# A change to a kernel

A Trainium2 kernel in raw Bass for eight cores. Each change is traced through the code before it is run; then its result is given, and at the end why.

## The inputs

From the reference program:

~~~python
D_MODEL = 1024
BATCH = 8
SEQ = 4096
DEPTH = 2
MLSTM_HEADS = 4
MLSTM_HEAD_DIM = D_MODEL // 8
MLSTM_WIDTH = MLSTM_HEADS * MLSTM_HEAD_DIM
MLSTM_CHUNK = 64
MLA_HEADS = 4
MLA_NOPE_DIM = D_MODEL // 8
MLA_ROPE_DIM = 64
MLA_V_DIM = D_MODEL // 8
MLA_Q_LORA = D_MODEL // 4
MLA_KV_LORA = D_MODEL // 8
MLA_WIDTH = MLA_HEADS * MLA_V_DIM
ROPE_THETA = 10000.0
ATTN_BLOCK = 128
POOL_WINDOWS = (2, 4, 8, 16)
POOL_GROUPS = len(POOL_WINDOWS)
POOL_GROUP_DIM = D_MODEL // POOL_GROUPS
FFN_DIM = ((8 * D_MODEL // 3 + 127) // 128) * 128
CONV_WIDTH = 3
LN_EPS = 1e-5
RMS_EPS = 1e-6
DEEPNORM_ALPHA = (2 * DEPTH) ** 0.25
DEEPNORM_BETA = (8 * DEPTH) ** -0.25
N_EVEN = (DEPTH + 1) // 2
N_ODD = DEPTH // 2
IN_SIZES = (MLSTM_WIDTH, MLSTM_WIDTH, MLSTM_WIDTH, MLSTM_WIDTH, MLSTM_HEADS, MLSTM_HEADS,
            MLA_Q_LORA, MLA_KV_LORA, MLA_ROPE_DIM)
IN_COLS = sum(IN_SIZES)
def setup_inputs(seed: int = 0) -> dict:
    key = jax.random.key(seed)
    ks = jax.random.split(key, 24)
    f32 = jnp.float32
    def nrm(k, shape, scale):
        return jax.random.normal(k, shape, f32) * scale
    x = jax.random.normal(ks[0], (BATCH, SEQ, D_MODEL), f32)
    positions = (jnp.arange(SEQ, dtype=jnp.int32)[None, :]
                 + jax.random.randint(ks[1], (BATCH, 1), 0, 1024, dtype=jnp.int32))
    v_lo = 2 * MLSTM_WIDTH
    even_w_in = nrm(ks[2], (N_EVEN, D_MODEL, IN_COLS), D_MODEL ** -0.5)
    even_w_in = even_w_in.at[..., v_lo:v_lo + MLSTM_WIDTH].multiply(DEEPNORM_BETA)
    even_b_igate = -2.0 + nrm(ks[3], (N_EVEN, MLSTM_HEADS), 0.1)
    even_b_fgate = jnp.linspace(3.0, 6.0, MLSTM_HEADS, dtype=f32)[None] + nrm(ks[4], (N_EVEN, MLSTM_HEADS), 0.1)
    even_mlstm_norm = 1.0 + nrm(ks[5], (N_EVEN, MLSTM_WIDTH), 0.05)
    even_q_norm = 1.0 + nrm(ks[6], (N_EVEN, MLA_Q_LORA), 0.05)
    even_kv_norm = 1.0 + nrm(ks[7], (N_EVEN, MLA_KV_LORA), 0.05)
    even_w_uq = nrm(ks[8], (N_EVEN, MLA_Q_LORA, MLA_HEADS * (MLA_NOPE_DIM + MLA_ROPE_DIM)), MLA_Q_LORA ** -0.5)
    w_ukv = nrm(ks[9], (N_EVEN, MLA_KV_LORA, MLA_HEADS, MLA_NOPE_DIM + MLA_V_DIM), MLA_KV_LORA ** -0.5)
    even_w_ukv = w_ukv.at[..., MLA_NOPE_DIM:].multiply(DEEPNORM_BETA).reshape(N_EVEN, MLA_KV_LORA, -1)
    even_w_out = nrm(ks[10], (N_EVEN, MLSTM_WIDTH + MLA_WIDTH, D_MODEL), DEEPNORM_BETA * (MLSTM_WIDTH + MLA_WIDTH) ** -0.5)
    odd_pool_w = nrm(ks[11], (N_ODD, POOL_GROUPS, POOL_GROUP_DIM, POOL_GROUP_DIM), DEEPNORM_BETA * POOL_GROUP_DIM ** -0.5)
    odd_layer_scale = 1.0 + nrm(ks[12], (N_ODD, D_MODEL), 0.1)
    ffn_w_up = nrm(ks[13], (DEPTH, D_MODEL, 2 * FFN_DIM), DEEPNORM_BETA * D_MODEL ** -0.5)
    ffn_conv_w = nrm(ks[14], (DEPTH, CONV_WIDTH, 2 * FFN_DIM), CONV_WIDTH ** -0.5)
    ffn_conv_b = nrm(ks[15], (DEPTH, 2 * FFN_DIM), 0.02)
    ffn_w_down = nrm(ks[16], (DEPTH, FFN_DIM, D_MODEL), DEEPNORM_BETA * FFN_DIM ** -0.5)
    ln_mix_g = 1.0 + nrm(ks[17], (DEPTH, D_MODEL), 0.05)
    ln_mix_b = nrm(ks[18], (DEPTH, D_MODEL), 0.02)
    ln_ffn_g = 1.0 + nrm(ks[19], (DEPTH, D_MODEL), 0.05)
    ln_ffn_b = nrm(ks[20], (DEPTH, D_MODEL), 0.02)
    return {"x": x, "positions": positions,
            "even_w_in": even_w_in, "even_b_igate": even_b_igate, "even_b_fgate": even_b_fgate,
            "even_mlstm_norm": even_mlstm_norm, "even_q_norm": even_q_norm, "even_kv_norm": even_kv_norm,
            "even_w_uq": even_w_uq, "even_w_ukv": even_w_ukv, "even_w_out": even_w_out,
            "odd_pool_w": odd_pool_w, "odd_layer_scale": odd_layer_scale,
            "ffn_w_up": ffn_w_up, "ffn_conv_w": ffn_conv_w, "ffn_conv_b": ffn_conv_b, "ffn_w_down": ffn_w_down,
            "ln_mix_g": ln_mix_g, "ln_mix_b": ln_mix_b, "ln_ffn_g": ln_ffn_g, "ln_ffn_b": ln_ffn_b}
~~~

## The kernel

This version passes the check below. Parts that the changes do not touch are left out, as marked.

~~~python
import numpy as np
import concourse.bass as bass
import concourse.mybir as mybir
from concourse.bass_utils import run_bass_kernel_spmd
F32 = mybir.dt.float32
BF16 = mybir.dt.bfloat16
I32 = mybir.dt.int32
ALU = mybir.AluOpType
AF = mybir.ActivationFunctionType
AX = mybir.AxisListType
D = 1024
S = 4096
FF = 2816
NT = S // 128
ALPHA = float((2 * 2) ** 0.25)
LN_EPS = 1e-5
RMS_EPS = 1e-6
ARENA_LO, ARENA_HI = 16512, 229344
SIZE = {F32: 4, BF16: 2, I32: 4}
PI = float(np.pi)
NWIN = 2696
ATT_SCALE = float(192 ** -0.5)
LNK = float(np.log(128 ** -0.5))
WIN = (2, 4, 8, 16)
CH = 1024
class Arena:
    def __init__(self, nc):
        self.nc = nc
        self.off = ARENA_LO
        self.n = 0
    def alloc(self, name, shape, dtype):
        nb = SIZE[dtype]
        for k in shape[1:]:
            nb *= k
        off = (self.off + 31) // 32 * 32
        assert off + nb <= ARENA_HI, ("SBUF overflow", name, off, nb)
        self.off = off + nb
        self.n += 1
        return self.nc.alloc_sbuf_tensor_at("%s_%d" % (name, self.n), list(shape), dtype, offset=off)
class Own:
    def __init__(self, sem):
        self.sem = sem
        self.n = 0
    def one(self):
        self.n += 1
        return 1
class Named:
    def __init__(self, **by):
        self.by = by
    def __getattr__(self, name):
        return self.by[name]
def semaphores(nc, text):
    by = {}
    for word in text.split():
        name, _, count = word.partition("*")
        by[name] = [nc.alloc_semaphore("%s%d" % (name, i)) for i in range(int(count))] if count else nc.alloc_semaphore(name)
    return Named(**by)
def interleave(gens):
    gens = [g for g in gens if g is not None]
    while gens:
        for g in list(gens):
            try:
                next(g)
            except StopIteration:
                gens.remove(g)
def meet(e, s, k):
    e.drain().then_inc(s.phase_met, 1)
    e.wait_ge(s.phase_met, 5 * k)
def mixer_memory(nc, A, ps):
# ... lines 70 to 74 left out
    m.by.update(
# ... lines 76 to 85 left out
        APT=a("APT", [128, 512], BF16), Xs=a("Xs", [128, 4, 129], F32), sq=a("sq", [128, 4, 128], F32),
# ... lines 87 to 89 left out
        PT=[a("PT", [128, 512], BF16) for _ in range(3)], y=[a("y", [128, D], BF16) for _ in range(2)],
# ... lines 91 to 102 left out
WIN_GROUPS = ((2048, 2440), (0, 512), (512, 1024), (1024, 2048))
# ... lines 104 to 166 left out
def setup_vector(v, s, own, m):
# ... lines 168 to 175 left out
    v.wait_ge(own.sem, own.n)
    v.scalar_tensor_tensor(m.ang[:], m.kf[:], -6.28125, m.ang[:], op0=ALU.mult, op1=ALU.add).then_inc(own.sem, own.one())
    v.wait_ge(own.sem, own.n)
    v.scalar_tensor_tensor(m.ang[:], m.kf[:], -float(2 * np.pi - 6.28125), m.ang[:], op0=ALU.mult,
                           op1=ALU.add).then_inc(own.sem, own.one())
    v.wait_ge(own.sem, own.n)
    v.tensor_scalar(m.r2[:], m.ang[:], PI / 2, None, op0=ALU.add).then_inc(own.sem, own.one())
    for r in (m.r2, m.ang):
        v.wait_ge(own.sem, own.n)
        v.tensor_scalar(m.kf[:], r[:], PI, None, op0=ALU.is_gt).then_inc(own.sem, own.one())
        v.wait_ge(own.sem, own.n)
        v.scalar_tensor_tensor(r[:], m.kf[:], -2 * PI, r[:], op0=ALU.mult, op1=ALU.add).then_inc(own.sem, own.one())
        v.wait_ge(own.sem, own.n)
        v.tensor_scalar(m.kf[:], r[:], -PI, None, op0=ALU.is_lt).then_inc(own.sem, own.one())
        v.wait_ge(own.sem, own.n)
        v.scalar_tensor_tensor(r[:], m.kf[:], 2 * PI, r[:], op0=ALU.mult, op1=ALU.add).then_inc(s.angle_ready, 1)
        v.wait_ge(s.angle_ready, 1 if r is m.r2 else 2)
    v.wait_ge(s.rope_weights_staged, 16 * 5)
# ... lines 194 to 214 left out
def setup_scalar(a, s, m):
    a.wait_ge(s.angle_ready, 1)
    a.activation(m.r2[:], m.r2[:], AF.Sin).then_inc(s.rope_made, 1)
    a.wait_ge(s.angle_ready, 2)
    a.activation(m.ang[:], m.ang[:], AF.Sin).then_inc(s.rope_made, 1)
    a.wait_ge(s.consts_made, 1)
BEATS = 20
USES = 22
(U_CQ, U_MS, U_QM, U_YT, U_KM, U_NUM, U_NUM1, U_GC, U_W0, U_KV, U_KV1, U_CQT, U_V, U_W1, U_KT, U_UQN, U_OG, U_UQR, U_KR,
 U_KN, U_XT, U_VU) = range(USES)
def bf(t):
    return t[:, :].bitcast(BF16)
def att_groups(i):
    return [(h, list(range(g, min(g + 4, i + 1)))) for h in range(4) for g in range(0, i + 1, 4)]
def att_base(i):
    return sum(4 * ((k + 4) // 4) for k in range(i))
def att_at(r, beat):
    if not 0 <= r - 1 < NT:
        return []
    n = len(att_groups(r - 1))
    return [k for k in range(n) if k * BEATS // n == beat]
def use_bank(m, r, k):
    return m.ps[5 + (r * USES + k) % 3]
def use_exists(r, k):
    if k in (U_MS, U_NUM, U_NUM1, U_KV, U_KV1):
        return 0 <= r - 1 < NT
    if k in (U_YT, U_W0, U_W1):
        return 0 <= r - 2 < NT
    if k == U_XT:
        return r + 1 < NT
    return 0 <= r < NT
# ... lines 246 to 294 left out
    def to_features(bank, w, cols, xT):
        for h in range(cols // 128):
            for k in range(8):
                t = e.matmul(bank[:, h * 128:(h + 1) * 128], w[:, k, h * 128:(h + 1) * 128], xT[:, k, :], start=k == 0, stop=k == 7)
        return t
    def to_tokens(bank, w, cols, xT):
        for k in range(8):
            t = e.matmul(bank[:, 0:cols], xT[:, k, :], w[:, k, 0:cols], start=k == 0, stop=k == 7)
        return t
    def x_transposes(t):
        b = t % 2
        e.wait_ge(s.xb_loaded[b], 16 * (t // 2 + 1))
        wait_bank(e, s, t - 1, U_XT)
        o = bf(use_bank(m, t - 1, U_XT))
        for k in range(8):
            i = e.transpose(o[:, k * 128:(k + 1) * 128], m.xb[b][:, k * 128:(k + 1) * 128], ident[:])
        i.then_inc(s.x_transposed, 1)
# ... lines 312 to 324 left out
    def values(i, n):
        h, kbs = att_groups(i)[n]
        g = att_base(i) + n
        acc = m.ps[h // 2][:, (h % 2) * 129:(h % 2) * 129 + 129]
        if kbs[0] == 0 and h % 2 == 0 and i:
            e.wait_ge(s.att_ready, 2 * (i - 1) + h // 2 + 1)
        e.wait_ge(s.p_ready, g + 1)
        for gi, kb in enumerate(kbs):
            t = e.matmul(acc, m.PT[g % 3][:, gi * 128:(gi + 1) * 128], m.vaug[:, kb, h, 0:129], start=kb == 0, stop=kb == i)
        t.then_inc(s.pv_summed, 1)
# ... lines 335 to 487 left out
def mixer_vector(v, s, own, m):
    def xT_copy(t):
        v.wait_ge(s.x_transposed, t + 1)
        v.tensor_copy(m.xT[t % 2][:], bf(use_bank(m, t - 1, U_XT)).rearrange("p (c t) -> p c t", c=8)).then_inc(s.xT_ready, 1)
    def project(r, beat):
        t, g, cs = r, m.gA[r % 2], m.cs[r % 2]
        if beat == 0:
            v.wait_ge(s.cq_summed, t + 1)
            if t >= 2:
                v.wait_ge(s.den_ready, t - 1)
                v.wait_ge(s.vscale_ready, t - 1)
                v.wait_ge(s.vscaled_ready, t - 1)
            v.tensor_tensor(g[:, 0:8], use_bank(m, r, U_CQ)[:, 0:8], m.bg[:], op=ALU.add).then_inc(s.gates_ready, 1)
        elif beat == 4:
            v.wait_ge(s.cq_squared, t + 1)
            v.tensor_reduce(m.gC[:, 0:1], m.csq[:, 0:256], AX.X, ALU.add).then_inc(own.sem, own.one())
            v.tensor_reduce(m.gC[:, 1:2], m.csq[:, 256:384], AX.X, ALU.add).then_inc(s.cq_sums_ready, 1)
        elif beat == 6:
            v.wait_ge(s.gates_summed, t + 1)
            v.tensor_copy(g[:, 12:20], use_bank(m, r, U_GC)[:, 0:8]).then_inc(s.gates_copied, 1)
            v.wait_ge(s.gates_copied, t + 1)
            v.tensor_tensor(g[:, 20:24], g[:, 0:4], g[:, 12:16], op=ALU.add).then_inc(s.gates_cum_ready, 1)
        elif beat == 8:
            v.wait_ge(s.cq_rms_ready, t + 1)
# ... lines 512 to 536 left out
        elif beat == 16:
# ... lines 538 to 541 left out
            v.wait_ge(s.kr_turned, t + 1)
            v.tensor_tensor(m.krT[:, t * 128:(t + 1) * 128], m.rk[:, 0, :], m.rk[:, 1, :], op=ALU.add).then_inc(s.kr_ready, 1)
        elif beat == 18:
            if t + 1 < NT:
# ... lines 546 to 550 left out
    def remember(r, beat):
# ... lines 552 to 570 left out
        elif beat == 9:
            for h in range(4):
# ... lines 573 to 577 left out
                v.scalar_tensor_tensor(m.U32[:, h, :], m.U32[:, h, :], m.ebt[(u - 1) % 3][:, h:h + 1], o, op0=ALU.mult,
                                       op1=ALU.add).then_inc(s.state_summed, 1)
        elif beat == 10:
            v.wait_ge(s.hm_squared, u + 1)
            v.tensor_reduce(gB[:, 8:12], m.sq[:], AX.X, ALU.add).then_inc(s.hm_sums_ready, 1)
        elif beat == 14:
            v.wait_ge(s.hm_rms_ready, u + 1)
# ... lines 585 to 604 left out
    def map_out(r, beat):
        w = r - 2
        xr, st = m.xr[w % 2], m.st
        if beat in (8, 11):
# ... lines 609 to 612 left out
            v.scalar_tensor_tensor(xr[:, n * 512:(n + 1) * 512], xr[:, n * 512:(n + 1) * 512], ALPHA,
                                   use_bank(m, r, U_W1 if n else U_W0)[:, :], op0=ALU.mult, op1=ALU.add).then_inc(s.mixed_ready, 1)
        elif beat == 12:
            if w:
# ... lines 617 to 623 left out
    def shift(w):
        v.wait_ge(s.mixed_scaled, w + 1)
        xr = m.xr[w % 2]
        v.tensor_tensor(xr[:], xr[:], m.gb[:, 1, :], op=ALU.add).then_inc(s.mixed_normed, 1)
    xT_copy(0)
    for r in range(NT + 2):
# ... lines 630 to 645 left out
def mixer_scalar(a, s, own, m):
    def exp_scores(i, n):
        h, kbs = att_groups(i)[n]
        g, nn = att_base(i) + n, len(kbs) * 128
        a.wait_ge(s.scores_summed, g + 1)
        if g >= 3:
            a.wait_ge(s.pv_summed, g - 2)
        a.activation(m.PT[g % 3][:, 0:nn], m.ps[2 + g % 3][:, 0:nn], AF.Exp, scale=ATT_SCALE).then_inc(s.p_ready, 1)
    def project(r, beat):
        t, g = r, m.gA[r % 2]
        if beat == 0:
# ... lines 657 to 662 left out
            a.wait_ge(own.sem, own.n)
            a.activation(g[:, 8:12], g[:, 8:12], AF.Ln, bias=m.cst[:, 0:1]).then_inc(s.softplus_ready, 1)
        elif beat == 2:
            a.wait_ge(s.qm_summed, t + 1)
# ... lines 667 to 674 left out
        elif beat == 7:
            a.wait_ge(s.gates_cum_ready, t + 1)
            a.activation(g[:, 24:28], g[:, 20:24], AF.Exp, bias=m.cst[:, 1:2]).then_inc(own.sem, own.one())
            a.activation(g[:, 28:32], g[:, 12:16], AF.Exp, scale=-1.0).then_inc(own.sem, own.one())
            if t >= 2:
# ... lines 680 to 685 left out
        elif beat == 14:
            a.wait_ge(s.og_summed, t + 1)
            a.activation(m.og[:], use_bank(m, r, U_OG)[:, :], AF.Exp, scale=-1.0).then_inc(s.og_exp_ready, 1)
            a.wait_ge(s.og_exp_ready, t + 1)
            a.activation(m.og[:], m.og[:], AF.Ln, bias=m.cst[:, 0:1]).then_inc(own.sem, own.one())
        elif beat == 15:
            a.wait_ge(own.sem, own.n)
# ... lines 693 to 699 left out
    def remember(r, beat):
        u = r - 1
        if beat == 5:
            for j in range(2):
                a.wait_ge(s.mnum_summed, 2 * u + j + 1)
                if u and j == 0:
                    a.wait_ge(s.hm_ready, u)
                a.activation(m.Xs[:, 2 * j:2 * j + 2, :].rearrange("p h d -> p (h d)"), use_bank(m, r, U_NUM + j)[:, 0:258],
                             AF.Copy).then_inc(s.mnum_ready, 1)
    def map_out(r, beat):
        w = r - 2
        if beat == 3:
            a.wait_ge(s.y_transposed, w + 1)
            a.activation(m.yT[:].rearrange("p c t -> p (c t)"), bf(use_bank(m, r, U_YT)), AF.Copy).then_inc(s.yT_ready, 1)
        elif beat == 18:
            a.wait_ge(s.mixed_rstd_ready, w + 1)
            xr = m.xr[w % 2]
            a.activation(xr[:], xr[:], AF.Identity, bias=m.st[:, 15:16], scale=m.st[:, 14:15]).then_inc(s.mixed_centred, 1)
    for r in range(NT + 2):
        u = r - 1
# ... lines 720 to 732 left out
def load_xb(p, s, m, x, t):
    if t >= 2:
        p.wait_ge(s.x_transposed, t - 1)
    p.dma_start(out=m.xb[t % 2][:], in_=x[t * 128:(t + 1) * 128, :]).then_inc(s.xb_loaded[t % 2], 16)
def mixer_pool(p, s, own, m, x, bf_weights):
    def project(r, beat):
# ... lines 739 to 748 left out
        elif beat == 5:
# ... lines 750 to 753 left out
            p.wait_ge(own.sem, own.n)
            p.tensor_scalar(gC[:, 2:4], gC[:, 2:4], RMS_EPS, None, op0=ALU.add).then_inc(own.sem, own.one())
            p.wait_ge(own.sem, own.n)
            p.tensor_tensor(gC[:, 2:4], gC[:, 2:4], m.cst[:, 2:4], op=ALU.pow).then_inc(s.cq_rms_ready, 1)
# ... lines 758 to 769 left out
        elif beat == 17:
            p.wait_ge(s.qr_turned, t + 1)
            p.wait_ge(s.og_gain_ready, t + 1)
            q = m.qT[t % 2][:, 4:8, :].rearrange("p (b k) t -> p b k t", k=2)
            p.tensor_tensor(q[0:64, :, 0, :], m.rq[0:64, 0, :, :], m.rq[0:64, 1, :, :], op=ALU.add).then_inc(own.sem, own.one())
            p.wait_ge(own.sem, own.n)
            p.tensor_tensor(q[64:128, :, 1, :], m.rq[64:128, 0, :, :], m.rq[64:128, 1, :, :], op=ALU.add).then_inc(s.qr_ready, 1)
            p.wait_ge(s.qr_ready, t + 1)
    def remember(r, beat):
# ... lines 779 to 784 left out
        elif beat == 11:
# ... lines 786 to 790 left out
            p.wait_ge(own.sem, own.n)
            p.tensor_scalar(gB[:, 16:20], gB[:, 16:20], 1.0 / 128, RMS_EPS, op0=ALU.mult, op1=ALU.add).then_inc(
                own.sem, own.one())
            p.wait_ge(own.sem, own.n)
# ... lines 795 to 805 left out
    def rstd(w):
        st = m.st
        p.wait_ge(s.mixed_var_ready, w + 1)
        p.tensor_scalar(st[:, 14:15], st[:, 13:14], LN_EPS, None, op0=ALU.add).then_inc(own.sem, own.one())
        p.wait_ge(own.sem, own.n)
        p.tensor_tensor(st[:, 14:15], st[:, 14:15], m.cst[:, 2:3], op=ALU.pow).then_inc(own.sem, own.one())
        p.wait_ge(own.sem, own.n)
        p.tensor_tensor(st[:, 15:16], st[:, 12:13], st[:, 14:15], op=ALU.mult).then_inc(own.sem, own.one())
        p.wait_ge(own.sem, own.n)
        p.tensor_scalar(st[:, 15:16], st[:, 15:16], -1.0, None, op0=ALU.mult).then_inc(s.mixed_rstd_ready, 1)
    def scale(w):
        p.wait_ge(s.mixed_centred, w + 1)
        xr = m.xr[w % 2]
        p.tensor_tensor(xr[:], xr[:], m.gb[:, 0, :], op=ALU.mult).then_inc(s.mixed_scaled, 1)
# ... lines 820 to 833 left out
    def load_cs(t):
        if t >= 2:
            q.wait_ge(s.kr_turned, t - 1)
            q.wait_ge(s.qr_turned, t - 1)
        for k in range(4):
            q.dma_start(out=m.cs[t % 2][k * 32:(k + 1) * 32], in_=tab[:, t // 8 * 32:t // 8 * 32 + 32, t % 8 * 128:t % 8 * 128 + 128].
                        rearrange("a p t -> p a t")).then_inc(s.cs_loaded[t % 2], 16)
    def load_xr(w):
        if w >= 2:
            q.wait_ge(s.mixed_stored[w % 2], 16 * (w // 2))
        q.dma_start(out=m.xr[w % 2][:], in_=x[w * 128:(w + 1) * 128, :]).then_inc(s.xr_loaded[w % 2], 16)
    def store(w):
        q.wait_ge(s.mixed_normed, w + 1)
        q.dma_start(out=x1[w * 128:(w + 1) * 128, :], in_=m.xr[w % 2][:]).then_inc(s.mixed_stored[w % 2], 16)
# ... lines 848 to 860 left out
TT = 512
NTT = S // TT
TILES = 2 * NTT
SLOTS = 44
NWD = 4
NY = 4
NXR = 7
HROWS = 25
DOWN_PLACE = {j: 26 + j for j in range(22)}
# ... lines 870 to 872 left out
LAST_NORM, LAST_SCALE, LAST_SHIFT, LAST_STORE, LAST_RELOAD = 27, 28, 30, 31, 33
TURN_AT = {15: 0, 19: 1, 25: 2, 32: 3}
BANKS = (0, 1, 2, 7)
PLACES = SLOTS * (TILES + 1)
def downs_at(g):
    tt, sl = divmod(g, SLOTS)
    return [(t, d) for t in (tt - 1, tt) if 0 <= t < TILES for d in range(44) if SLOTS * t + DOWN_PLACE[d] == g]
def step_at(g, first, tiles):
    gap = 7 if tiles is POOLED else 3
    w, r = divmod(g - SLOTS - first, SLOTS)
    return [(w, r // gap)] if r % gap == 0 and r < 4 * gap and w in tiles else []
def loaded(B):
    return 32 * (B // NXR) + 16
def stored(B):
    return 32 * (B // NXR) + 32
POOLED, LAST = range(NTT), range(NTT, TILES)
def bank_uses():
    uses = [("turn", 0, k) for k in range(4)]
    for g in range(PLACES):
        tt, sl = divmod(g, SLOTS)
        if tt < TILES:
            uses.append(("up", tt, sl))
        if tt + 1 < TILES and sl in TURN_AT:
            uses.append(("turn", tt + 1, TURN_AT[sl]))
        for kind, first in (("mapA", MAP), ("mapB", MAP + 2), ("poolA", POOL), ("poolB", POOL + 2)):
            uses += [(kind, w, k) for w, k in step_at(g, first, POOLED)]
    return uses
USE_LIST = bank_uses()
USE_AT = {u: n for n, u in enumerate(USE_LIST)}
def shared_bank(f, *use):
    return f.ps[BANKS[USE_AT[use] % 4]]
def wait_shared_bank(e, s, *use):
# ... lines 905 to 907 left out
    kind, tt, k = USE_LIST[n]
    if kind == "up":
        e.wait_ge(s.conv_summed, tt * 44 + k + 1)
    elif kind == "turn":
        e.wait_ge(s.fxT_ready, 4 * tt + k + 1)
# ... lines 913 to 927 left out
        hT=a("hT", [128, HROWS, TT], BF16), xT=[a("xT", [128, 8, TT], BF16) for _ in range(2)],
        wd=[a("wd", [128, 2, 512], BF16) for _ in range(NWD)], xb=[a("xb", [128, D], BF16) for _ in range(2)],
        y=[a("y", [128, TT], F32) for _ in range(NY)], nb=[a("nb", [128, D], BF16) for _ in range(2)],
        pT=a("pT", [128, 8, 128], BF16), hal=a("hal", [128, 44, 2], F32), H=a("H", [128, 44, 2], F32),
        ht=a("ht", [128, 2, 11], F32), st=a("st", [128, NXR, 16], F32), st2=a("st2", [128, NXR, 16], F32),
        mhalf=a("mhalf", [128, 1], F32), gcol=a("gcol", [128, 8], F32))
    xr0 = A.off
    f.by["xr"] = [a("xr", [128, D], F32) for _ in range(NXR)]
    end = A.off
    A.off = xr0
    f.by.update(stg=a("stg", [128, 8, 256], F32), lsb=a("lsb", [128, D], F32), idf=a("idf", [128, 128], F32),
                tmp=a("tmp", [128, 128], F32), rcn=a("rcn", [128, 128], F32), rci=a("rci", [128, 128], I32),
                brs=a("brs", [128, 512], F32), brm=a("brm", [128, 512], BF16))
    assert A.off <= end
    A.off = end
    return f
def trunk_tensor(e, s, f, c):
    def transposes(tt, k):
        m = 4 * tt + k
        e.wait_ge(s.xbs_loaded[m % 2], 16 * (m // 2 + 1))
        wait_shared_bank(e, s, "turn", tt, k)
        o = bf(shared_bank(f, "turn", tt, k))
        for q in range(8):
            t = e.transpose(o[:, q * 128:(q + 1) * 128], f.xb[m % 2][:, q * 128:(q + 1) * 128], c.ident[:])
        t.then_inc(s.fx_transposed, 1)
    def up(tt, sl):
        j, half = divmod(sl, 2)
        if tt % NTT == 0 and sl % 4 == 0:
            e.wait_ge(s.wup_loaded[j // 2], 64 * (tt // NTT + 1))
        if sl == 0:
            e.wait_ge(s.fxT_ready, 4 * (tt + 1))
        wait_shared_bank(e, s, "up", tt, sl)
        jj = j + 22 * half
        for q in range(8):
            t = e.matmul(shared_bank(f, "up", tt, sl)[:, :], f.wup[:, q, jj * 128:(jj + 1) * 128], f.xT[tt % 2][:, q, :],
                         start=q == 0, stop=q == 7)
        t.then_inc(s.up_summed, 1)
    def down(tt, d):
        n, j = divmod(d, 22)
        g = tt * 22 + d // 2
        if n == 0:
            e.wait_ge(s.h_ready, 22 * tt + j + 1)
        if d % 2 == 0:
            e.wait_ge(s.wd_loaded[g % NWD], 16 * (g // NWD + 1))
        for k in range(4):
            if j == 0 and (tt or n):
                e.wait_ge(s.down_added, 8 * tt + 4 * n + k - 3)
            t = e.matmul(f.ps[3 + k][:, :], f.hT[:, (tt * 22 + j) % HROWS, k * 128:(k + 1) * 128], f.wd[g % NWD][:, d % 2, :],
                         start=j == 0, stop=j == 21)
            if j == 21 and k < 3:
                t.then_inc(s.down_summed, 1)
        t.then_inc(s.down_done, 1)
    def pool(w, k, half):
        B = 4 * w + k
        use = ("poolB" if half else "poolA", w, k)
        wait_shared_bank(e, s, *use)
        e.wait_ge(s.n_ready, B + 1)
        W = f.Wc if B else f.Wc0
        for j in range(4 * half, 4 * half + 4):
            o = shared_bank(f, *use)[:, (j % 4) * 128:(j % 4 + 1) * 128]
            t = e.matmul(o, f.nb[B % 2][:, j * 128:(j + 1) * 128], W[:, j // 2, :], start=True, stop=B == 0)
            if B:
                t = e.matmul(o, f.nb[(B - 1) % 2][:, j * 128:(j + 1) * 128], f.Wp[:, j // 2, :], start=False, stop=True)
        t.then_inc(s.pool_summed, 1)
    def pool_map(w, k, half):
        B = 4 * w + k
        use = ("mapB" if half else "mapA", w, k)
        wait_shared_bank(e, s, *use)
        e.wait_ge(s.pT_ready, 2 * B + 2)
        o = shared_bank(f, *use)
        e.matmul(o[:, :], f.ones[:], f.brow[:, half * 512:(half + 1) * 512], start=True, stop=False)
        for g in (2 * half, 2 * half + 1):
            for q in range(2):
                t = e.matmul(o[:, (g % 2) * 256:(g % 2 + 1) * 256], f.pT[:, 2 * g + q, :], f.pw[:, 2 * g + q, :], start=False,
                             stop=2 * (g % 2) + q == 3)
        t.then_inc(s.pool_mapped, 1)
    for k in range(4):
        transposes(0, k)
    for g in range(PLACES):
        tt, sl = divmod(g, SLOTS)
        if tt < TILES:
            up(tt, sl)
        for t, d in downs_at(g):
            down(t, d)
        if tt + 1 < TILES and sl in TURN_AT:
            transposes(tt + 1, TURN_AT[sl])
        if tt == 1 and sl == 28:
            e.wait_ge(s.windows_ready, 4)
            e.wait_ge(s.pool_weights_ready, 2)
        for half in range(2):
            for w, k in step_at(g, MAP + 2 * half, POOLED):
                pool_map(w, k, half)
        for half in range(2):
            for w, k in step_at(g, POOL + 2 * half, POOLED):
                pool(w, k, half)
def trunk_scalar(a, s, f):
    def xT_copy(tt, k):
        a.wait_ge(s.fx_transposed, 4 * tt + k + 1)
        a.activation(f.xT[tt % 2][:, :, k * 128:(k + 1) * 128], bf(shared_bank(f, "turn", tt, k)).rearrange("p (c t) -> p c t", c=8),
                     AF.Copy).then_inc(s.fxT_ready, 1)
    def tap2(i):
        tt, sl = divmod(i, 44)
        j, half = divmod(sl, 2)
        jj = j + 22 * half
        p, y, cw = shared_bank(f, "up", tt, sl), f.y[i % NY], f.cw[tt // NTT]
        if sl in (0, 22):
            a.wait_ge(s.halo_taken, 2 * tt + 1 + sl // 22)
        a.wait_ge(s.up_summed, i + 1)
        if i >= NY:
            a.wait_ge(s.h_ready, (i - NY) // 2 + 1)
        a.activation(f.hal[:, jj, :], p[:, TT - 2:TT], AF.Copy)
        a.activation(y[:], p[:, :], AF.Identity, bias=cw[:, jj, 3:4], scale=cw[:, jj, 2:3]).then_inc(s.tap2_ready, 1)
        a.wait_ge(s.tap2_ready, i + 1)
        a.activation(y[:, 0:1], y[:, 0:1], AF.Identity, bias=f.H[:, jj, 0:1])
        a.activation(y[:, 1:2], y[:, 1:2], AF.Identity, bias=f.H[:, jj, 1:2]).then_inc(s.edges_ready, 1)
    def silu(i):
        y = f.y[i % NY]
        a.wait_ge(s.conv_summed, i + 1)
        a.activation(y[:], y[:], AF.Silu).then_inc(s.silu_ready, 1)
    def normalize_half(w, k):
        B = 4 * w + k
        st = f.st
        a.wait_ge(s.frstd_ready, B + 1)
        if B:
            a.wait_ge(s.pool_summed, 2 * B)
        a.activation(f.nb[B % 2][:], f.xr[B % NXR][:], AF.Identity, bias=st[:, B % NXR, 15:16], scale=st[:, B % NXR, 14:15]).then_inc(
            s.n_ready, 1)
    def normalize(w, k):
        B = 4 * w + k
        z, st = f.xr[B % NXR], f.st
        if w < NTT:
            a.wait_ge(s.n_ready, B + 1)
        else:
            a.wait_ge(s.frstd_ready, B + 1)
        a.activation(z[:], z[:], AF.Identity, bias=st[:, B % NXR, 15:16], scale=st[:, B % NXR, 14:15]).then_inc(s.fz_centred, 1)
    def pT_copy(w, k, half):
        B = 4 * w + k
        a.wait_ge(s.pool_summed, 2 * B + half + 1)
        if B:
            a.wait_ge(s.pool_mapped, 2 * B)
        o = shared_bank(f, "poolB" if half else "poolA", w, k)
        a.activation(f.pT[:, 4 * half:4 * half + 4, :].rearrange("p c t -> p (c t)"), o[:, :], AF.Copy).then_inc(s.pT_ready, 1)
    def normalize_pooled(w, k):
        B = 4 * w + k
        z, st = f.xr[B % NXR], f.st2
        a.wait_ge(s.prstd_ready, B + 1)
        a.activation(z[:], z[:], AF.Identity, bias=st[:, B % NXR, 15:16], scale=st[:, B % NXR, 14:15]).then_inc(s.pz_centred, 1)
    a.wait_ge(s.cw_loaded, 32)
    for k in range(4):
        xT_copy(0, k)
    for g in range(PLACES):
        tt, sl = divmod(g, SLOTS)
        i = g - 1
        if 0 <= i < TILES * 44:
            tap2(i)
            if i % 2 == 1:
                silu(i - 1)
        if tt + 1 < TILES and sl - 1 in TURN_AT:
            xT_copy(tt + 1, TURN_AT[sl - 1])
        for w, k in step_at(g, HALF, POOLED):
            normalize_half(w, k)
        for w, k in step_at(g, NORM, POOLED) + step_at(g, LAST_NORM, LAST):
            normalize(w, k)
        for half in range(2):
            for w, k in step_at(g, TURNED + 2 * half, POOLED):
                pT_copy(w, k, half)
        for w, k in step_at(g, NORM2, POOLED):
            normalize_pooled(w, k)
def trunk_vector(v, s, own, f):
    def taps_and_gate(i):
        tt, sl = divmod(i, 44)
        j, half = divmod(sl, 2)
        jj = j + 22 * half
        y = f.y[i % NY]
        if i < TILES * 44:
            p, cw = shared_bank(f, "up", tt, sl), f.cw[tt // NTT]
            v.wait_ge(s.tap2_ready, i + 1)
            v.scalar_tensor_tensor(y[:, 2:TT], p[:, 0:TT - 2], cw[:, jj, 0:1], y[:, 2:TT], op0=ALU.mult, op1=ALU.add).then_inc(
                own.sem, own.one())
            tap0 = own.n
        if i % 2 == 0 and i >= 2:
            gate(i // 2 - 1)
        if i < TILES * 44:
            v.wait_ge(s.edges_ready, i + 1)
            v.wait_ge(own.sem, tap0)
            v.scalar_tensor_tensor(y[:, 1:TT], p[:, 0:TT - 1], cw[:, jj, 1:2], y[:, 1:TT], op0=ALU.mult, op1=ALU.add).then_inc(
                s.conv_summed, 1)
    def gate(m):
        yg, yv = f.y[(2 * m) % NY], f.y[(2 * m + 1) % NY]
        v.wait_ge(s.silu_ready, m + 1)
        v.wait_ge(s.conv_summed, 2 * m + 2)
        if m >= HROWS:
            t, j = divmod(m - HROWS, 22)
            v.wait_ge(s.down_done, 44 * t + 22 + j + 1)
        v.tensor_tensor(f.hT[:, m % HROWS, :], yg[:], yv[:], op=ALU.mult).then_inc(s.h_ready, 1)
    def residual(tt, n, k):
        B = 4 * tt + k
        z = f.xr[B % NXR]
        if n == 0:
            v.wait_ge(s.xr_moved[B % NXR], loaded(B))
        if k < 3:
            v.wait_ge(s.down_summed, 6 * tt + 3 * n + k + 1)
        else:
            v.wait_ge(s.down_done, 44 * tt + 22 * (n + 1))
        v.scalar_tensor_tensor(z[:, n * 512:(n + 1) * 512], z[:, n * 512:(n + 1) * 512], ALPHA, f.ps[3 + k][:, :],
                               op0=ALU.mult, op1=ALU.add).then_inc(s.down_added, 1)
    def stats(tt, n, k):
        B = 4 * tt + k
        z, st = f.xr[B % NXR], f.st[:, B % NXR, :]
        if n == 0 and B >= NXR:
            v.wait_ge(s.fz_centred, B - NXR + 1)
        v.wait_ge(s.down_added, 8 * tt + 4 * n + k + 1)
        v.bn_stats(st[:, 6 * n:6 * n + 6], z[:, n * 512:(n + 1) * 512]).then_inc(own.sem, own.one())
        if n:
            v.wait_ge(own.sem, own.n)
            v.bn_aggr(st[:, 12:14], st[:, 0:12]).then_inc(s.fvar_ready, 1)
    def add_pooled(w, k, half):
        B = 4 * w + k
        z = f.xr[B % NXR][:, half * 512:(half + 1) * 512]
        v.wait_ge(s.fz_scaled, B + 1)
        v.wait_ge(s.pool_mapped, 2 * B + half + 1)
        v.tensor_tensor(z, z, shared_bank(f, "mapB" if half else "mapA", w, k)[:, :], op=ALU.add).then_inc(s.pool_added, 1)
    def stats_pooled(w, k, half):
        B = 4 * w + k
        z, st = f.xr[B % NXR], f.st2[:, B % NXR, :]
        if half == 0 and B >= NXR:
            v.wait_ge(s.pz_centred, B - NXR + 1)
        v.wait_ge(s.pool_added, 2 * B + half + 1)
        v.bn_stats(st[:, 6 * half:6 * half + 6], z[:, half * 512:(half + 1) * 512]).then_inc(own.sem, own.one())
        if half:
            v.wait_ge(own.sem, own.n)
            v.bn_aggr(st[:, 12:14], st[:, 0:12]).then_inc(s.pvar_ready, 1)
    def shift(w, k):
        B = 4 * w + k
        z = f.xr[B % NXR]
        if B == 4 * NTT:
            v.wait_ge(s.shift_loaded, 32)
        if w < NTT:
            v.wait_ge(s.pz_scaled, B + 1)
        else:
            v.wait_ge(s.fz_scaled, B + 1)
        v.tensor_tensor(z[:], z[:], f.shift[:], op=ALU.add).then_inc(s.fnormed, 1)
    def window_inverse(g):
        v.wait_ge(s.window_count_ready, g + 1)
        v.reciprocal(f.rcn[:], f.rcn[:]).then_inc(s.window_inverse_ready, 1)
    def pool_weight(j):
        if j == 0:
            v.wait_ge(s.stage_loaded, 16 * 4)
        w = v.scalar_tensor_tensor(f.pw[:, j, :], f.stg[:, j, :], f.gcol[:, j:j + 1], f.lsb[:, (j // 2) * 256:(j // 2 + 1) * 256],
                                   op0=ALU.mult, op1=ALU.mult)
        w.then_inc(s.pool_weights_ready if j == 7 else own.sem, 1 if j == 7 else own.one())
    def shift_rows(half):
        b, r, mid = f.shift[:, half * 512:(half + 1) * 512], f.brs, f.brm
        row = f.brow[:, half * 512:(half + 1) * 512]
        v.tensor_scalar(b, b, ALPHA, None, op0=ALU.mult).then_inc(own.sem, own.one())
        v.wait_ge(own.sem, own.n)
        v.tensor_copy(row, b).then_inc(own.sem, own.one())
        v.wait_ge(own.sem, own.n)
        v.tensor_tensor(r[:], b, row, op=ALU.subtract).then_inc(own.sem, own.one())
        v.wait_ge(own.sem, own.n)
        v.tensor_copy(mid[:], r[:]).then_inc(own.sem, own.one())
        v.wait_ge(own.sem, own.n)
        v.tensor_tensor(r[:], r[:], mid[:], op=ALU.subtract).then_inc(own.sem, own.one())
        v.tensor_copy(row[32:64, :], mid[32:64, :]).then_inc(own.sem, own.one())
        v.wait_ge(own.sem, own.n)
        done = v.tensor_copy(row[64:96, :], r[64:96, :])
        done.then_inc(s.pool_weights_ready if half else own.sem, 1 if half else own.one())
    v.wait_ge(s.cw_loaded, 32)
    for g in range(PLACES):
        tt, sl = divmod(g, SLOTS)
        i = g - 1
        if 0 <= i <= TILES * 44:
            taps_and_gate(i)
        if tt == 0:
            if 8 <= sl < 12:
                window_inverse(sl - 8)
            if 14 <= sl < 22:
                pool_weight(sl - 14)
            if sl in (24, 28):
                shift_rows((sl - 24) // 4)
        if tt >= 1:
            if 4 <= sl < 8:
                residual(tt - 1, 0, sl - 4)
            if sl in (9, 10, 11, 12):
                stats(tt - 1, 0, sl - 9)
            if 23 <= sl < 27:
                residual(tt - 1, 1, sl - 23)
        for w, k in step_at(g, STATS, POOLED) + step_at(g, STATS, LAST):
            stats(w, 1, k)
# ... lines 1217 to 1226 left out
def trunk_pool(p, s, own, f, x_in, x_mid):
    def load(m):
        if m >= 4 * TILES:
            return
        if m >= 2:
            p.wait_ge(s.fx_transposed, m - 1)
        L, b = divmod(m, 4 * NTT)
        if L:
            p.wait_ge(s.xr_moved[b % NXR], stored(b))
        p.dma_start(out=f.xb[m % 2][:], in_=(x_mid if L else x_in)[b * 128:(b + 1) * 128, :]).then_inc(s.xbs_loaded[m % 2], 16)
    def halo(tt, b):
# ... lines 1238 to 1241 left out
        if tt:
            p.wait_ge(s.conv_summed, (tt - 1) * 44 + 22 * (b + 1))
        if tt % NTT == 0:
            p.memset(Hv[:, :, lo:hi, :], 0.0).then_inc(s.halo_taken, 1)
        else:
            p.tensor_tensor(Hv[:, :, lo:hi, 0], halv[:, :, lo:hi, 1], cwv[:, :, lo:hi, 1], op=ALU.mult).then_inc(own.sem, own.one())
            p.tensor_tensor(f.ht[:, :, :], halv[:, :, lo:hi, 0], cwv[:, :, lo:hi, 0], op=ALU.mult).then_inc(own.sem, own.one())
            p.tensor_tensor(Hv[:, :, lo:hi, 1], halv[:, :, lo:hi, 1], cwv[:, :, lo:hi, 0], op=ALU.mult).then_inc(own.sem, own.one())
            p.wait_ge(own.sem, own.n)
            p.tensor_tensor(Hv[:, :, lo:hi, 0], Hv[:, :, lo:hi, 0], f.ht[:, :, :], op=ALU.add).then_inc(s.halo_taken, 1)
        p.wait_ge(s.halo_taken, 2 * tt + b + 1)
    def rstd(st, ready, value, done):
        p.wait_ge(ready, value)
        p.tensor_scalar(st[:, 14:15], st[:, 13:14], LN_EPS, None, op0=ALU.add).then_inc(own.sem, own.one())
        p.wait_ge(own.sem, own.n)
        p.tensor_tensor(st[:, 14:15], st[:, 14:15], f.mhalf[:], op=ALU.pow).then_inc(own.sem, own.one())
        p.wait_ge(own.sem, own.n)
        p.tensor_tensor(st[:, 15:16], st[:, 12:13], st[:, 14:15], op=ALU.mult).then_inc(own.sem, own.one())
        p.wait_ge(own.sem, own.n)
        p.tensor_scalar(st[:, 15:16], st[:, 15:16], -1.0, None, op0=ALU.mult).then_inc(done, 1)
    def scale(w, k):
        B = 4 * w + k
        z = f.xr[B % NXR]
        p.wait_ge(s.fz_centred, B + 1)
        if B == 4 * NTT:
            p.wait_ge(s.gain_loaded, 48)
        p.tensor_tensor(z[:], z[:], f.gain[0][:], op=ALU.mult).then_inc(s.fz_scaled, 1)
    def scale_pooled(w, k):
        B = 4 * w + k
        z = f.xr[B % NXR]
        p.wait_ge(s.pz_centred, B + 1)
        p.tensor_tensor(z[:], z[:], f.gain[1][:], op=ALU.mult).then_inc(s.pz_scaled, 1)
    def keep(t, pattern, cm, base, op):
        p.wait_ge(own.sem, own.n)
        p.affine_select(out=t, in_=t, compare_op=op, fill=0.0, base=base, pattern=pattern, channel_multiplier=cm).then_inc(
            own.sem, own.one())
# ... lines 1278 to 1304 left out
    for q in (0, 32, 64):
        p.memset(f.ones[q:q + 1, :], 1.0).then_inc(own.sem, own.one())
        p.wait_ge(own.sem, own.n)
    p.wait_ge(s.cw_loaded, 32)
    halo(0, 0)
    halo(0, 1)
# ... lines 1311 to 1313 left out
    keep(f.idf[:], [[-1, 128]], 1, 0, ALU.is_equal)
    p.wait_ge(own.sem, own.n)
    for g, w in enumerate(WIN):
        windows(g, w)
    p.wait_ge(s.gain_loaded, 32)
    p.tensor_scalar(f.gain[0][:], f.gain[0][:], ALPHA, None, op0=ALU.mult).then_inc(own.sem, own.one())
    p.wait_ge(own.sem, own.n)
    for g in range(PLACES):
        tt, sl = divmod(g, SLOTS)
        if sl == 0 and 1 <= tt < TILES:
            halo(tt, 1)
        if sl == 24 and tt + 1 < TILES:
            halo(tt + 1, 0)
        if sl - 1 in TURN_AT:
            load(4 * tt + TURN_AT[sl - 1] + 6)
        for w, k in step_at(g, RSTD, POOLED) + step_at(g, RSTD, LAST):
            B = 4 * w + k
            rstd(f.st[:, B % NXR, :], s.fvar_ready, B + 1, s.frstd_ready)
        for w, k in step_at(g, SCALE, POOLED) + step_at(g, LAST_SCALE, LAST):
            scale(w, k)
        for w, k in step_at(g, RSTD2, POOLED):
            B = 4 * w + k
            rstd(f.st2[:, B % NXR, :], s.pvar_ready, B + 1, s.prstd_ready)
        for w, k in step_at(g, SCALE2, POOLED):
            scale_pooled(w, k)
def load_up(q, s, f, w_up, j):
    w_up_v = w_up.rearrange("(c p) (h j n) -> p c h j n", p=128, h=2, j=22)
    wv = f.wup[:, :, :].rearrange("p c (h j n) -> p c h j n", h=2, j=22)
    for h in range(2):
        q.dma_start(out=wv[:, :, h, j, :], in_=w_up_v[:, :, h, j, :]).then_inc(s.wup_loaded[j // 2], 16)
def trunk_sync(q, s, f, x_in, x_mid, x_out, prm, pool, w_up, wdn):
    wdv = [w.rearrange("(j b p) (n c) -> n j p b c", p=128, b=2, n=2) for w in wdn]
    def load_down(g):
        if g >= NWD:
            q.wait_ge(s.down_done, 2 * (g - NWD) + 2)
        tt, r = divmod(g, 22)
        n, jp = divmod(r, 11)
        q.dma_start(out=f.wd[g % NWD][:], in_=wdv[tt // NTT][n, jp]).then_inc(s.wd_loaded[g % NWD], 16)
    def load_x(B):
        if B >= NXR:
            q.wait_ge(s.xr_moved[B % NXR], stored(B - NXR))
        L, b = divmod(B, 4 * NTT)
        if L:
            q.wait_ge(s.xr_moved[b % NXR], stored(b))
        q.dma_start(out=f.xr[B % NXR][:], in_=(x_mid if L else x_in)[b * 128:(b + 1) * 128, :]).then_inc(s.xr_moved[B % NXR], 16)
    def store(B):
        L, b = divmod(B, 4 * NTT)
        q.wait_ge(s.fnormed, B + 1)
        q.dma_start(out=(x_out if L else x_mid)[b * 128:(b + 1) * 128, :], in_=f.xr[B % NXR][:]).then_inc(
            s.xr_moved[B % NXR], 16)
    for l in range(2):
        q.dma_start(out=f.cw[l][:], in_=prm[l].cwb).then_inc(s.cw_loaded, 16)
    for j in range(4):
        load_up(q, s, f, w_up[0], j)
    q.dma_start(out=f.stg[:], in_=pool.pool_w.rearrange("g (cc p) d -> p (g cc) d", p=128)).then_inc(s.stage_loaded, 16)
    q.dma_start(out=f.lsb[:], in_=pool.lscale.partition_broadcast(128)).then_inc(s.stage_loaded, 16)
    q.dma_start(out=f.gcol[:], in_=pool.gcol).then_inc(s.stage_loaded, 16)
    q.dma_start(out=f.shift[:], in_=prm[0].b.partition_broadcast(128)).then_inc(s.stage_loaded, 16)
    q.dma_start(out=f.gain[0][:], in_=prm[0].g.partition_broadcast(128)).then_inc(s.gain_loaded, 16)
    q.dma_start(out=f.gain[1][:], in_=pool.ln_g.partition_broadcast(128)).then_inc(s.gain_loaded, 16)
    for j in range(4, 22):
        load_up(q, s, f, w_up[0], j)
    for g in range(NWD):
        load_down(g)
    q.wait_ge(s.windows_ready, 4)
    q.wait_ge(s.pool_weights_ready, 2)
    q.dma_start(out=f.shift[:], in_=pool.ln_b.partition_broadcast(128)).then_inc(s.shift_loaded, 16)
    q.wait_ge(s.shift_loaded, 16)
    for B in range(NXR):
        load_x(B)
    for g in range(26, PLACES):
        tt, sl = divmod(g, SLOTS)
        for t, d in downs_at(g - 1):
            if d % 2 == 1 and t * 22 + d // 2 + NWD < TILES * 22:
                load_down(t * 22 + d // 2 + NWD)
        if tt == NTT - 1 and sl % 2 == 0 and sl:
            q.wait_ge(s.up_summed, g)
            load_up(q, s, f, w_up[1], sl // 2 - 1)
        if tt == NTT and sl == 0:
            q.wait_ge(s.up_summed, g)
            load_up(q, s, f, w_up[1], 21)
        for w, k in step_at(g, STORE, POOLED) + step_at(g, LAST_STORE, LAST):
            store(4 * w + k)
        for w, k in step_at(g, RELOAD, POOLED) + step_at(g, LAST_RELOAD, LAST):
            if 4 * w + k + NXR < 4 * TILES:
                load_x(4 * w + k + NXR)
        if tt == NTT + 1 and sl == 12:
            q.wait_ge(s.fz_scaled, 4 * NTT)
            q.dma_start(out=f.gain[0][:], in_=prm[1].g.partition_broadcast(128)).then_inc(s.gain_loaded, 16)
        if tt == NTT + 1 and sl == 24:
            q.wait_ge(s.fnormed, 4 * NTT)
            q.dma_start(out=f.shift[:], in_=prm[1].b.partition_broadcast(128)).then_inc(s.shift_loaded, 16)
    for k in range(NXR):
        q.wait_ge(s.xr_moved[k], 32 * ((4 * TILES - k + NXR - 1) // NXR))
SEMAPHORES = """phase_met own_vector own_scalar own_pool
ident_made consts_made win_loaded*4 wout_loaded rope_weights_staged weights_scaled mixer_consts_loaded
pos_loaded angle_ready rope_made rope_stored
xb_loaded*2 cs_loaded*2 x_transposed xT_ready qm_summed qm_ready km_summed km_ready kr_summed kr_turned kr_ready ktok_summed
ktok_ready vm_summed og_summed og_exp_ready og_ready og_gain_ready cq_summed cq_ready cq_squared cq_sums_ready gates_ready
softplus_ready gates_summed gates_copied gates_cum_ready decay_ready cq_rms_ready cqn_ready cq_transposed cqT_ready qn_summed
qn_ready qr_summed qr_turned qr_ready kn_summed kn_ready v_summed v_ready
mscores_summed ascore_ready vscaled_ready vscale_ready mnum_summed mnum_ready kv_summed state_summed state_ready den_ready
hm_squared hm_sums_ready hm_rms_ready hm_ready
xr_loaded*2 scores_summed p_ready pv_summed att_ready y_transposed yT_ready wout_summed mixed_ready mixed_var_ready
mixed_rstd_ready mixed_centred mixed_scaled mixed_normed mixed_stored*2 ffn_weights_cast
wup_loaded*11 wd_loaded*4 up_summed halo_taken tap2_ready edges_ready conv_summed silu_ready h_ready cw_loaded gain_loaded shift_loaded
stage_loaded xr_moved*7 xbs_loaded*2 down_summed down_done down_added fvar_ready frstd_ready fz_centred fz_scaled fnormed
fx_transposed fxT_ready n_ready pool_summed pT_ready pool_mapped pool_added pvar_ready prstd_ready pz_centred
pz_scaled windows_ready window_count_ready window_inverse_ready pool_weights_ready"""
def build_full():
    nc = bass.Bass("TRN2", target_bir_lowering=False)
    def ein(name, shape, dtype=F32):
        return nc.dram_tensor(name, list(shape), dtype, kind="ExternalInput").ap()
    def scratch(name, shape, dtype=F32):
        return nc.dram_tensor(name, list(shape), dtype, kind="Internal").ap()
    x = ein("x", [S, D])
    prmA = Named(pos=ein("pos", [S], I32), w_in=ein("w_in", [D, 2504]), bgate=ein("bgate", [8]), mnorm=ein("mnorm", [512]),
                 qnorm=ein("qnorm", [128, 2]), kvnorm=ein("kvnorm", [128, 1]), w_uq=ein("w_uq", [256, 768]),
                 w_ukv=ein("w_ukv", [128, 1024]), w_out=ein("w_out", [D, D]), rope_freq=ein("rope_freq", [128, 1]),
                 ln_g=ein("ln_mix_g0", [D]), ln_b=ein("ln_mix_b0", [D]))
    ffn = [Named(w_up=ein("w_up%d" % l, [D, 2 * FF]), cwb=ein("cwb%d" % l, [128, 44, 4]), w_dn=ein("w_dn%d" % l, [FF, D]),
                 g=ein("ln_ffn_g%d" % l, [D]), b=ein("ln_ffn_b%d" % l, [D])) for l in range(2)]
    prmC = Named(pool_w=ein("pool_w", [4, 256, 256]), gcol=ein("gcol", [128, 8]), lscale=ein("lscale", [D]), ln_g=ein("ln_mix_g1", [D]),
                 ln_b=ein("ln_mix_b1", [D]))
    out = nc.dram_tensor("out", [S, D], F32, kind="ExternalOutput").ap()
    x1, x3 = (scratch("x%d" % k, [S, D]) for k in (1, 3))
    tab = scratch("ropetab", [2, 128, CH])
    wup_bf = [scratch("wup%d_bf" % l, [D, 2 * FF], BF16) for l in range(2)]
    wdn_bf = [scratch("wdn%d_bf" % l, [FF, D], BF16) for l in range(2)]
    bf_weights = []
    for l in range(2):
        bf_weights += [(wup_bf[l][k * 128:(k + 1) * 128, :], ffn[l].w_up[k * 128:(k + 1) * 128, :]) for k in range(8)]
        bf_weights += [(wdn_bf[l][k * 704:(k + 1) * 704, :], ffn[l].w_dn[k * 704:(k + 1) * 704, :]) for k in range(4)]
    A = Arena(nc)
    ps = [nc.alloc_psum_tensor("psb%d" % i, [128, 512], F32) for i in range(8)]
    c = Named(ident=A.alloc("ident", [128, 128], BF16), eps=A.alloc("eps", [128, 2], F32))
    low = A.off
    ma = mixer_memory(nc, A, ps)
    A.off = low
    f = trunk_memory(A, ps)
    s = semaphores(nc, SEMAPHORES)
    with nc.Block() as block:
        @block.tensor
        def _(e):
            mixer_tensor(e, s, ma, c)
            meet(e, s, 1)
            trunk_tensor(e, s, f, c)
        @block.scalar
        def _(a):
            own = Own(s.own_scalar)
            setup_scalar(a, s, ma)
            mixer_scalar(a, s, own, ma)
            meet(a, s, 1)
            trunk_scalar(a, s, f)
        @block.vector
        def _(v):
            own = Own(s.own_vector)
            setup_vector(v, s, own, ma)
            mixer_vector(v, s, own, ma)
            meet(v, s, 1)
            trunk_vector(v, s, own, f)
        @block.gpsimd
        def _(p):
            own = Own(s.own_pool)
            setup_pool(p, s, own, ma, c, prmA, lambda t: load_xb(p, s, ma, x, t))
            mixer_pool(p, s, own, ma, x, bf_weights)
            meet(p, s, 1)
            trunk_pool(p, s, own, f, x1, x3)
        @block.sync
        def _(q):
            setup_sync(q, s, ma, prmA, tab)
            mixer_sync(q, s, ma, x, x1, tab)
            meet(q, s, 1)
            trunk_sync(q, s, f, x1, x3, out, ffn, prmC, wup_bf, wdn_bf)
    return nc
def host_cwb(conv_w, conv_b):
    a = np.concatenate([conv_w, conv_b[None, :]], axis=0)
    return np.ascontiguousarray(a.reshape(4, 44, 128).transpose(2, 1, 0))
def host_inputs(inp, bi):
    f32 = np.float32
    m = {}
    m["x"] = np.ascontiguousarray(inp["x"][bi])
    m["pos"] = np.ascontiguousarray(inp["positions"][bi]).astype(np.int32)
    m["w_in"] = np.ascontiguousarray(inp["even_w_in"][0])
    m["bgate"] = np.concatenate([inp["even_b_igate"][0], inp["even_b_fgate"][0]]).astype(f32)
    m["mnorm"] = np.ascontiguousarray(inp["even_mlstm_norm"][0])
    m["qnorm"] = np.ascontiguousarray(inp["even_q_norm"][0].reshape(2, 128).T)
    m["kvnorm"] = np.ascontiguousarray(inp["even_kv_norm"][0].reshape(128, 1))
    m["w_uq"] = np.ascontiguousarray(inp["even_w_uq"][0])
    m["w_ukv"] = np.ascontiguousarray(inp["even_w_ukv"][0])
    m["w_out"] = np.ascontiguousarray(inp["even_w_out"][0])
    m["rope_freq"] = (f32(10000.0) ** (-(np.arange(128) % 32).astype(f32) * f32(2) / f32(64))).astype(f32).reshape(128, 1)
    m["ln_mix_g0"] = np.ascontiguousarray(inp["ln_mix_g"][0])
    m["ln_mix_b0"] = np.ascontiguousarray(inp["ln_mix_b"][0])
    m["ln_mix_g1"] = np.ascontiguousarray(inp["ln_mix_g"][1])
    m["ln_mix_b1"] = np.ascontiguousarray(inp["ln_mix_b"][1])
    for l in range(2):
        m["w_up%d" % l] = np.ascontiguousarray(inp["ffn_w_up"][l])
        m["cwb%d" % l] = host_cwb(inp["ffn_conv_w"][l], inp["ffn_conv_b"][l])
        m["w_dn%d" % l] = np.ascontiguousarray(inp["ffn_w_down"][l])
        m["ln_ffn_g%d" % l] = np.ascontiguousarray(inp["ln_ffn_g"][l])
        m["ln_ffn_b%d" % l] = np.ascontiguousarray(inp["ln_ffn_b"][l])
    m["pool_w"] = np.ascontiguousarray(inp["odd_pool_w"][0])
    m["gcol"] = np.ascontiguousarray(inp["ln_ffn_g"][0].reshape(8, 128).T)
    m["lscale"] = np.ascontiguousarray(inp["odd_layer_scale"][0])
    return m
_CACHE = {}
def kernel(**inputs):
    inp = {k: np.asarray(v) for k, v in inputs.items()}
    if "nc" not in _CACHE:
        _CACHE["nc"] = build_full()
    nc = _CACHE["nc"]
    in_maps = [host_inputs(inp, bi) for bi in range(8)]
    res = run_bass_kernel_spmd(nc, in_maps, core_ids=list(range(8)))
    return np.stack([np.asarray(r["out"]) for r in res.results], axis=0).astype(np.float32)
~~~

## The check

Each version is built for the chip and then run in the instruction-level simulator with its race detector on. The run must end, and the outputs must be finite and agree with the reference within bounds. A version can fail by a data race, a semaphore race, a deadlock, NaN or inf, wrong values, a read of memory that it has not written, or a refusal by the build. The simulator fills memory that was never written with NaN and refuses most reads of bytes that still belong to an earlier tile. The race detector takes semaphore waits and drains, with what follows from them, as order. Queue order serves between TensorE's matmuls and transposes, except in the row-tile case below; on another engine it does not order a compute instruction's write after an earlier compute instruction's read, whatever the distance. It also counts as data races, when nothing orders them, two engines on one PSUM bank and 32-partition quadrant, reads included; two matmuls from different row tiles of one tiling mode into one bank and quadrant; and two Pool instructions in which different Q7 cores both read or both write the same 16 partitions, the cores being counted from each operand's start partition. A wait on an engine's compute instruction covers its earlier compute instructions. Most reads of SBUF or PSUM bytes last written under another tensor's name are refused, padding included.

## Change 1, to the kernel above

~~~diff
--- before.py
+++ after.py
@@ -1030,16 +1030,11 @@
         j, half = divmod(sl, 2)
         jj = j + 22 * half
         p, y, cw = shared_bank(f, "up", tt, sl), f.y[i % NY], f.cw[tt // NTT]
-        if sl in (0, 22):
-            a.wait_ge(s.halo_taken, 2 * tt + 1 + sl // 22)
         a.wait_ge(s.up_summed, i + 1)
         if i >= NY:
             a.wait_ge(s.h_ready, (i - NY) // 2 + 1)
         a.activation(f.hal[:, jj, :], p[:, TT - 2:TT], AF.Copy)
         a.activation(y[:], p[:, :], AF.Identity, bias=cw[:, jj, 3:4], scale=cw[:, jj, 2:3]).then_inc(s.tap2_ready, 1)
-        a.wait_ge(s.tap2_ready, i + 1)
-        a.activation(y[:, 0:1], y[:, 0:1], AF.Identity, bias=f.H[:, jj, 0:1])
-        a.activation(y[:, 1:2], y[:, 1:2], AF.Identity, bias=f.H[:, jj, 1:2]).then_inc(s.edges_ready, 1)
     def silu(i):
         y = f.y[i % NY]
         a.wait_ge(s.conv_summed, i + 1)
@@ -1102,13 +1097,15 @@
         if i < TILES * 44:
             p, cw = shared_bank(f, "up", tt, sl), f.cw[tt // NTT]
             v.wait_ge(s.tap2_ready, i + 1)
+            if sl in (0, 22):
+                v.wait_ge(s.halo_taken, 2 * tt + 1 + sl // 22)
+            v.tensor_tensor(y[:, 0:2], y[:, 0:2], f.H[:, jj, :], op=ALU.add).then_inc(own.sem, own.one())
             v.scalar_tensor_tensor(y[:, 2:TT], p[:, 0:TT - 2], cw[:, jj, 0:1], y[:, 2:TT], op0=ALU.mult, op1=ALU.add).then_inc(
                 own.sem, own.one())
             tap0 = own.n
         if i % 2 == 0 and i >= 2:
             gate(i // 2 - 1)
         if i < TILES * 44:
-            v.wait_ge(s.edges_ready, i + 1)
             v.wait_ge(own.sem, tap0)
             v.scalar_tensor_tensor(y[:, 1:TT], p[:, 0:TT - 1], cw[:, jj, 1:2], y[:, 1:TT], op0=ALU.mult, op1=ALU.add).then_inc(
                 s.conv_summed, 1)
@@ -1416,7 +1413,7 @@
 hm_squared hm_sums_ready hm_rms_ready hm_ready
 xr_loaded*2 scores_summed p_ready pv_summed att_ready y_transposed yT_ready wout_summed mixed_ready mixed_var_ready
 mixed_rstd_ready mixed_centred mixed_scaled mixed_normed mixed_stored*2 ffn_weights_cast
-wup_loaded*11 wd_loaded*4 up_summed halo_taken tap2_ready edges_ready conv_summed silu_ready h_ready cw_loaded gain_loaded shift_loaded
+wup_loaded*11 wd_loaded*4 up_summed halo_taken tap2_ready conv_summed silu_ready h_ready cw_loaded gain_loaded shift_loaded
 stage_loaded xr_moved*7 xbs_loaded*2 down_summed down_done down_added fvar_ready frstd_ready fz_centred fz_scaled fnormed
 fx_transposed fxT_ready n_ready pool_summed pT_ready pool_mapped pool_added pvar_ready prstd_ready pz_centred
 pz_scaled windows_ready window_count_ready window_inverse_ready pool_weights_ready"""
~~~

### Trace

1. The diff, hunk by hunk.
   - Scalar `tap2`: drops the wait on `halo_taken` at `sl in (0, 22)`, the wait on `tap2_ready`, and both edge activations on `y[:, 0:1]` and `y[:, 1:2]` with `edges_ready`. The writes to `f.hal[:, jj, :]` and `y` stay.
   - Vector `taps_and_gate`: gains the `halo_taken` wait and a `tensor_tensor` add of `f.H[:, jj, :]` into `y[:, 0:2]`, with an `own.sem` increment. The `edges_ready` wait goes.
   - Semaphore list: `edges_ready` removed.

2. Is the new add legal and fed? `y[:, 0:2]` and `f.H[:, jj, :]` are both [128, 2] F32 in SBUF from partition 0, so both inputs start in one quadrant. `y` was written in full by the activation that increments `tap2_ready`, which vector waits for at i+1. `H` is written by Pool's `halo`, whose last instruction increments `halo_taken`. Vector waits for 1 at i=0, 2 at i=22, 3 at i=44. At i=1 the queue already passed the wait for 1. The inputs are ready.

3. Does the second tap see the edge? The add increments `own.sem`, then tap 0 does, and `tap0 = own.n` is taken after both. `v.wait_ge(own.sem, tap0)` precedes the write of `y[:, 1:TT]`, and thus covers both. Tap 0 writes columns 2 to 511 and the add writes 0 to 1, so those two do not overlap.

4. Values: column 0 receives H0 and column 1 receives H1, the same contributions as the old biases. Only the float order of column 1 is unaffected in any large way.

5. Can Pool overwrite `H` under the new reader? `halo(tt, b)` waits for `conv_summed` of `(tt - 1) * 44 + 22 * (b + 1)`. That increment follows the vector add on the same engine and past its `own.sem` wait. The reads of the previous tile are finished.

6. Which waits left with the removed block? Scalar's wait on `halo_taken` did a second job. Pool's `halo` reads `halv[:, :, lo:hi, 1]` and `halv[:, :, lo:hi, 0]`. The lines defining `halv`, `lo` and `hi` are left out; `f.ht` being [128, 2, 11] and the 22-slot halves show two groups of 11 columns. `hal` has one copy, [128, 44, 2], and scalar rewrites it in every tile: `a.activation(f.hal[:, jj, :], p[:, TT - 2:TT], AF.Copy)`. The old wait kept that rewrite after Pool's read of the previous tile. Does another wait now order them?

7. First trip, tt=0: `halo(0, 0)` and `halo(0, 1)` take the `tt % NTT == 0` branch, a memset of `H`. They do not read `hal`, so nothing conflicts.

8. tt=1, first half. Pool reaches `halo(1, 0)` at g=24, waits for `conv_summed` 22, reads `hal`, and increments `halo_taken` to 3. Scalar reaches `tap2(44)` at g=45, jj=0. Its waits are `up_summed` 45 and `h_ready` (44-4)//2+1 = 21.
   - `h_ready` 21 is gate 20, which stands on convolutions 40 and 41 of tile 0. Vector's latest halo wait by then was for 2, at i=22.
   - The preceding scalar step, i=43, ran `silu(42)` on `conv_summed` 43, again within tile 0.
   - `up_summed` 45 needs `fxT_ready` 8, hence token blocks 4 to 7. Their last Pool load is `load(7)`, at sl=20 of tile 0, before `halo(1, 0)` in Pool's queue. The loads after it, at sl 26 and 33, are blocks 8 and 9 for tile 2.
   - Pool's `frstd_ready` for w=0 cannot help: `step_at` starts w=0 at g ≥ 44 and it needs the n=1 residual, placed at sl 23 of tile 1.

9. Vector's new wait for `halo_taken` 3 comes at i=44, after `tap2_ready` 45, so it follows scalar's rewrite. Scalar learns of it only through `silu(44)`, run after `tap2(45)`. The writes of `hal[:, 0, :]` and `hal[:, 22, :]` by `tap2(44)` and `tap2(45)` therefore have nothing placing them after Pool's read.

10. Second half: `halo(1, 1)` is issued at Pool's g=44. `tap2(66)` writes `hal[:, 11, :]` after `up_summed` 67 and `h_ready` 32; gate 31 stands on convolution 63, where vector had waited only for 3, not 4. `silu(64)` gives `conv_summed` 65, still short. Pool's next load after this halo, block 10, is consumed at sl 25. The same gap appears.

11. Can the run stop instead? `halo(1, 0)` needs only `conv_summed` 22 and vector's wait for 3 needs only that halo, so no cycle arises. In time Pool likely reads long before scalar writes, so values may stay right, but distance is not order: the Trainium skill's overview says engines run independently and synchronise only through semaphores.

12. Weighing: the add, its operands and its completion wait hold. The lost write-after-read order on `f.hal` between Pool and scalar is first met at tile 1, and it is structural on every schedule. The forecast is a data race on `hal`; wrong values would be only a rare consequence of it.

Verdict before the run: it fails with a data race (chance of passing: 4 in 100).

### Result

The version failed with a data race.

~~~text
RaceCondition: Single-core race (core 0)
WRITE(hal_100_142) without proper synchronization with prior op READ(hal_100_142) which is Pool instruction #805, but this WRITE is only synchronized with Pool instructions through #800.
Prior Instruction I-44814 :  PL TensorTensor out=[dt.float32@H_101_143_set+1:[[88, 128], [44, 2], [2, 11]]] in=[dt.float32@hal_100_142_set+1:[[88, 128], [44, 2], [2, 11]], dt.float32@cw_73_115_set:[[176, 128], [88, 2], [4, 11]]] op=AluOpType.mult  update:S[own_pool]++1
Current Instruction I-29899 : ACT Activation out=[dt.float32@hal_100_142_set:[[88, 128], [1, 2]]] in=[dt.float32@psb0_set+510:[[512, 128], [1, 2]], 0, 1, 0] func=ActivationFunctionType.Copy 
~~~

## Trying a fix

Steps 6 and 8 found this. Pool #805 is `halo`'s third multiply, reading `hal` slot 1; I-29899 is `tap2`'s copy into `hal[:, 0, :]`, ordered only through #800. The deleted scalar wait must return: vector's wait comes after `tap2_ready`. It also covers step 10's half.

~~~diff
--- before.py
+++ after.py
@@ -1031,4 +1031,6 @@
         jj = j + 22 * half
         p, y, cw = shared_bank(f, "up", tt, sl), f.y[i % NY], f.cw[tt // NTT]
+        if sl in (0, 22):
+            a.wait_ge(s.halo_taken, 2 * tt + 1 + sl // 22)
         a.wait_ge(s.up_summed, i + 1)
         if i >= NY:
~~~

The increment of `halo_taken` follows Pool's wait on `own.sem`, so it covers all three reads of `hal`; scalar then rewrites each half after its halo. The counts are the old ones, and each halo needs only convolutions of the previous tile, so no cycle arises. Vector's add keeps its own waits and `tap0` covers it. The small remaining risk is an order that the removed wait on `tap2_ready` gave. Chance of passing: 95 in 100.

The patched version passed the check.

The run confirms that the restored wait removes the race with the rest of the change in place; the patched version was not run on a chip. The patch cures the fault and gives up Scalar's freedom to start a half before its halo. Vector's own halo wait is now implied by `tap2_ready`. In the forecast, "needs only convolutions of the previous tile" is too narrow: Pool's queue first holds `load(7)`, which waits for `fx_transposed` 6.

## Why change 1 failed

A write must be ordered after another engine's earlier read, and the architecture page of the Trainium skill lets only semaphores order engines. Before the change, Scalar's halo wait served the edge biases and also kept each half of the single-copy `hal` intact until Pool had read it. A chip could be harmed: a late Pool would read the new tail; not run.

The trace in hindsight. The forecast was right. Steps 6 and 8 decided it.

Step 4, "Only the float order of column 1 is unaffected": column 0's order is also unchanged.

Step 9, "only through `silu(44)`": that is the first path; `tap2(46)`'s `h_ready` 22 carries it too, since gate 21 follows Vector's halo wait.

Step 11, "needs only `conv_summed` 22": Pool's queue also holds earlier loads; still no cycle arose, and the patched version ran to its end.

Step 6 inferred the left-out column groups; the message's [44, 2], [2, 11] agrees with them. The second-half gap of step 10 was not reported separately; the restored wait at sl 22 closes it in the patched version.

To carry over. When a wait moves to another engine along with a read, list every later access on the old engine that it also ordered, especially rewrites of a single-copy buffer that the signalling engine reads. Check whether the new wait comes before or after those rewrites.
